# A change to a kernel

A Trainium2 kernel in raw Bass. Each change is traced through the code before it is run; then its result is given, and at the end why.

## The inputs

From the reference program:

~~~python
D_MODEL = 1024
BATCH = 1
SEQ = 512
DEPTH = 1
D_MIX = D_MODEL
N_MIXERS = 4
GROUP_W = D_MIX // N_MIXERS
HEAD_DIM = 64
N_HEADS_G = GROUP_W // HEAD_DIM
SSD_STATE = 128
SSD_CONV = 4
SSD_CHUNK = 128
RWKV_DECAY_LORA = 32
RWKV_A_LORA = 32
RWKV_GATE_LORA = 64
RWKV_GN_EPS = 64e-5
GLA_DK = GROUP_W // 2
GLA_HEAD_K = GLA_DK // N_HEADS_G
GLA_GATE_LORA = 16
GLA_GATE_TAU = 16.0
GLA_CHUNK = 64
MLSTM_CONV = 4
MLSTM_CHUNK = 64
N_EXPERTS = 32
TOP_K = 4
D_EXPERT = D_MODEL
SWIGLU_LIMIT = 7.0
SWIGLU_ALPHA = 1.702
EXPERT_BLOCK = 128
PLE_DIM = 256
DEEPNORM_ALPHA = (2 * DEPTH) ** 0.25
DEEPNORM_BETA = (8 * DEPTH) ** -0.25
LN_EPS = 1e-5
NORM_EPS = 1e-5
SSD_SPLITS = (GROUP_W, GROUP_W, SSD_STATE, SSD_STATE, N_HEADS_G)
RWKV_SPLITS = (GROUP_W, GROUP_W, GROUP_W, RWKV_DECAY_LORA, RWKV_A_LORA, RWKV_GATE_LORA)
GLA_SPLITS = (GLA_DK, GLA_DK, GROUP_W, GLA_GATE_LORA, GROUP_W)
MLSTM_SPLITS = (GROUP_W, GROUP_W, GROUP_W, N_HEADS_G, N_HEADS_G, GROUP_W)
DEPTH_2 = 2
def setup_inputs(seed=0):
    out = dict(first_inputs(seed))
    for name, value in second_inputs(seed + 1).items():
        if name != "x":
            out[name + "_2"] = value
    return out
def setup_inputs(seed=0):
    import zlib
    import numpy as np
    out = dict(_drawn_inputs(seed))
    spreads = {}
    factors = {'mlstm_i_b': 8.0,
     'da_lambda_2': 3.295,
     'da_norm_g_2': 21.443,
     'hg_lb_fwd_2': 8.0,
     'hg_lb_bwd_2': 8.0,
     'hg_norm_g_2': 29.585,
     'conv_b_2': 6.618,
     'mem_2': 3.163,
     'w_mem_kv_2': 3.192}
    for name, (base, spread) in spreads.items():
        noise = np.random.default_rng([zlib.crc32(name.encode()), seed]).standard_normal(out[name].shape)
        drawn = base * np.exp(spread * noise) if base else spread * noise
        out[name] = __import__('jax').numpy.asarray(drawn.astype(out[name].dtype))
    for name, factor in factors.items():
        out[name] = (out[name] * factor).astype(out[name].dtype)
    return out
~~~

## The kernel

This version passes the check below. Parts that the changes do not touch are left out, as marked.

~~~python
from contextlib import ExitStack, contextmanager
import numpy as np
import concourse.bass as bass
from concourse import mybir
F32 = mybir.dt.float32
I32 = mybir.dt.int32
F32R = mybir.dt.float32r
ALU = mybir.AluOpType
ACT = mybir.ActivationFunctionType
AX = mybir.AxisListType
P = 128
S = 512
NT = S // P
D = 1024
# ... lines 15 to 17 left out
FF = 2816
FT = FF // P
# ... lines 20 to 46 left out
def constants():
# ... lines 48 to 59 left out
    quad = (s // 4 == t // 4) & (s <= t)
# ... lines 61 to 138 left out
def stage(nc, *names):
    with ExitStack() as ctx:
        sems = [ctx.enter_context(nc.semaphore(n)) for n in names]
# ... lines 142 to 146 left out
def lasting(nc, *names):
    with ExitStack() as ctx:
        sems = [ctx.enter_context(nc.semaphore(n)) for n in names]
# ... lines 150 to 167 left out
        self.spare, self.last_square, self.ahead = None, None, None
    def sb(self, ctx, name, shape, dtype=F32):
        self.made += 1
        return ctx.enter_context(self.nc.sbuf_tensor(f"{name}_{self.made}", shape, dtype))
# ... lines 172 to 194 left out
def split(K, x, high, low):
    nc = K.nc
    with stage(nc, "high_ready", "low_ready") as (block, high_ready, low_ready):
        @block.scalar
        def _(act):
            for k in range(x.shape[1]):
                nc.scalar.activation(high[:, k, :], x[:, k, :], ACT.Copy).then_inc(high_ready, 1)
        @block.vector
        def _(dve):
            for k in range(x.shape[1]):
                dve.wait_ge(high_ready, k + 1)
                nc.vector.tensor_tensor(low[:, k, :], x[:, k, :], high[:, k, :], ALU.subtract).then_inc(low_ready, 1)
def project(K, w, n_tiles, kt, high, low, n, out, residual=None, alpha=1.0, ring=4):
# ... lines 208 to 210 left out
    with ExitStack() as ctx:
        raw = K.sb(ctx, "w_raw", [P, ring, kt * P])
# ... lines 213 to 215 left out
        with stage(nc, *[f"loaded{r}" for r in range(ring)], "high_ready", "low_ready", "product", "taken") as (block, *sems):
            loaded, (high_ready, low_ready, product, taken) = sems[:ring], sems[ring:]
            @block.sync
            def _(sp):
                for r in range(ring):
                    sp.dma_start(raw[:, r, :], w[r]).then_inc(loaded[r], 16)
                if rounds > 1:
                    with sp.Fori(1, rounds) as i:
                        for r in range(ring):
                            sp.wait_ge(low_ready, (i - 1) * ring + (r + 1))
                            sp.dma_start(raw[:, r, :], w[bass.ds(i * ring + r, 1), :, :].rearrange("a p k -> (a p) k")).then_inc(loaded[r], 16)
            @block.scalar
            def _(act):
                def round_of(i, first):
                    for r in range(ring):
# ... lines 231 to 233 left out
                        nc.scalar.activation(wh[:, r, :], raw[:, r, :], ACT.Copy).then_inc(high_ready, 1)
# ... lines 235 to 239 left out
            def _(dve):
# ... lines 241 to 249 left out
                def round_of(i, first):
                    for r in range(ring):
                        dve.wait_ge(high_ready, i * ring + (r + 1))
                        nc.vector.tensor_tensor(wl[:, r, :], raw[:, r, :], wh[:, r, :], ALU.subtract).then_inc(low_ready, 1)
# ... lines 254 to 263 left out
            def _(pe):
                def round_of(i, first):
                    for r in range(ring):
                        pe.wait_ge(high_ready, i * ring + (r + 1))
# ... lines 268 to 273 left out
                        pe.wait_ge(low_ready, i * ring + (r + 1))
# ... lines 275 to 283 left out
def parts_of(K, x, n=S):
# ... lines 285 to 294 left out
        self.K, self.x, self.m, self.mu, self.var, self.sq = K, x, m, mu, var, sq
# ... lines 296 to 305 left out
        self.K.nc.tensor.matmul(self.mu, weight, total, start=True, stop=True).then_inc(self.shift, 1)
# ... lines 307 to 327 left out
def quarter_sums(K, out, sq, weight=None, stop=False):
# ... lines 329 to 332 left out
class Norm:
    def __init__(self, K, x, gain, bias, mu, spare, sq, root, sems, idle, high=None, low=None):
        self.idle = idle
        self.K, self.x, self.gain, self.bias, self.mu, self.spare, self.sq = K, x, gain, bias, mu, spare, sq
        self.root, self.high, self.low = root, high, low
        (self.mean_ready, self.centred, self.squared, self.var_ready, self.root_ready, self.inverse, self.spread,
         self.scaled, self.biased, self.high_ready, self.low_ready) = sems
# ... lines 340 to 355 left out
        nc, K = self.K.nc, self.K
# ... lines 357 to 388 left out
        nc, K = self.K.nc, self.K
# ... lines 390 to 404 left out
    def act_results(self, act):
        nc = self.K.nc
        for j in range(DT):
# ... lines 408 to 410 left out
            else:
                nc.scalar.activation(self.high[:, j, :], self.x[:, j, :], ACT.Identity, bias=self.bias(j)).then_inc(self.high_ready, 1)
    def act_bias(self, act, j):
        act.wait_ge(self.low_ready, j + 1)
        self.K.nc.scalar.activation(self.x[:, j, :], self.x[:, j, :], ACT.Identity, bias=self.bias(j)).then_inc(self.biased, 1)
    def dve(self, dve, mean_made):
        nc, K, x = self.K.nc, self.K, self.x
# ... lines 418 to 439 left out
    def dve_results(self, dve, centre=None):
        nc, x = self.K.nc, self.x
        dve.wait_ge(self.spread, 1)
        def low_part(j):
            dve.wait_ge(self.high_ready, j + 1)
            nc.vector.scalar_tensor_tensor(self.low[:, j, :], x[:, j, :], self.bias(j), self.high[:, j, :], ALU.add, ALU.subtract).then_inc(self.low_ready, 1)
# ... lines 446 to 510 left out
class MemoryTiles:
    def __init__(self, K, a, mem, raw, wh, wl, out):
        self.nc, self.a, self.mem, self.raw, self.wh, self.wl, self.out = K.nc, a, mem, raw, wh, wl, out
        self.high, self.low, self.count = K.mem_parts[:, 0, :, :], K.mem_parts[:, 1, :, :], 2 * MEM_TILES
    def signals(self, sems):
        self.mem_in, self.split_h, self.split_l = sems[0:3]
        self.loaded, (self.w_high, self.w_low, self.product, self.taken), self.stored = sems[3:5], sems[5:9], sems[9:11]
    def sync_mem(self, sp):
        sp.dma_start(self.mem, self.a["mem_2"]).then_inc(self.mem_in, 16)
    def sync_load(self, sp, t):
        if t >= 2:
            sp.wait_ge(self.w_low, t - 1)
        sp.dma_start(self.raw[t % 2][:, :], self.a["w_mem_kv_2"][t // MEM_TILES][t % MEM_TILES]).then_inc(self.loaded[t % 2], 16)
# ... lines 524 to 546 left out
    def scalar_mem(self, act):
        act.wait_ge(self.mem_in, 16)
        self.nc.scalar.activation(self.high, self.mem, ACT.Copy).then_inc(self.split_h, 1)
    def scalar_high(self, act, t):
# ... lines 551 to 553 left out
        self.nc.scalar.activation(self.wh[t % 2][:, :], self.raw[t % 2][:, :], ACT.Copy).then_inc(self.w_high, 1)
# ... lines 555 to 564 left out
    def vector_low(self, dve, t):
# ... lines 566 to 568 left out
        self.nc.vector.tensor_tensor(self.wl[t % 2][:, :], self.raw[t % 2][:, :], self.wh[t % 2][:, :], ALU.subtract).then_inc(self.w_low, 1)
# ... lines 570 to 1151 left out
def opening(K, a, x, y, U, lora, gate_up, g, bonus, e):
# ... lines 1153 to 1161 left out
    with ExitStack() as c1:
        high = K.sb(c1, "x_high", [P, DT, S], F32R)
        low = K.sb(c1, "x_low", [P, DT, S], F32R)
        raw = K.sb(c1, "w_raw", [P, 2, D])
# ... lines 1166 to 1191 left out
        py, pz, pzt = ([G[:, 2 * f + i, :].rearrange("p (g t) -> p g t", t=64) for i in range(2)] for f in range(3))
# ... lines 1193 to 1215 left out
        with stage(nc, *names) as (block, *sems):
# ... lines 1217 to 1224 left out
            def _(sp):
                sp.dma_start(x[:, 0:4, :], a["x"][:, 0:4, :]).then_inc(x_in0, 16)
                sp.dma_start(raw[:, 0, :], a["w_in"][IN_ORDER[0]]).then_inc(loaded[0], 16)
                sp.dma_start(x[:, 4:8, :], a["x"][:, 4:8, :]).then_inc(x_in1, 16)
                sp.dma_start(raw[:, 1, :], a["w_in"][IN_ORDER[1]]).then_inc(loaded[1], 16)
# ... lines 1230 to 1233 left out
                for n in range(2, U_TILES):
# ... lines 1235 to 1237 left out
                    sp.wait_ge(low_ready, n - 1)
                    sp.dma_start(raw[:, n % 2, :], a["w_in"][IN_ORDER[n]]).then_inc(loaded[n % 2], 16)
                sp.wait_ge(const_in, 64)
            @block.tensor
            def _(pe):
                def tile(n, half=None):
                    o = W[:, n % 2, :]
                    ks = range(DT) if half is None else range(4 * half, 4 * half + 4)
                    if not half:
                        pe.wait_ge(high_ready, n + 1)
# ... lines 1248 to 1255 left out
                    if not half:
                        pe.wait_ge(low_ready, n + 1)
# ... lines 1258 to 1447 left out
            def _(act):
# ... lines 1449 to 1452 left out
                def high_part(n):
                    act.wait_ge(loaded[n % 2], 16 * (n // 2) + 16)
                    if n >= 2:
                        act.wait_ge(product, n - 1)
                    nc.scalar.activation(wh[:, n % 2, :], raw[:, n % 2, :], ACT.Copy).then_inc(high_ready, 1)
# ... lines 1458 to 1567 left out
            def _(dve):
# ... lines 1569 to 1572 left out
                def low_part(n):
                    dve.wait_ge(high_ready, n + 1)
                    nc.vector.tensor_tensor(wl[:, n % 2, :], raw[:, n % 2, :], wh[:, n % 2, :], ALU.subtract).then_inc(low_ready, 1)
# ... lines 1576 to 1792 left out
def arrival(K, a, x, y, gates, kept, saved, gain, bias):
    nc = K.nc
    with ExitStack() as ctx:
        high = K.sb(ctx, "y_high", [P, DT, S], F32R)
        low = K.sb(ctx, "y_low", [P, DT, S], F32R)
        raw = K.sb(ctx, "w_raw", [P, 3, D])
# ... lines 1799 to 1829 left out
        with stage(nc, *names, *NORM_SEMS) as (block, *sems):
# ... lines 1831 to 1840 left out
            def _(sp):
                def weights(n):
                    if n >= 3:
                        sp.wait_ge(w_split_l, n - 2)
                    sp.dma_start(raw[:, n % 3, :], a["w_out"][n]).then_inc(loaded[n % 3], 16)
# ... lines 1846 to 1924 left out
            def _(act):
                def high_part(n):
                    act.wait_ge(loaded[n % 3], 16 * (n // 3) + 16)
                    if n >= 2:
                        act.wait_ge(product, n - 1)
                    nc.scalar.activation(wh[:, n % 2, :], raw[:, n % 3, :], ACT.Copy).then_inc(w_split_h, 1)
# ... lines 1931 to 1947 left out
            def _(dve):
                step = Own(dve, own)
                def low_part(n):
# ... lines 1951 to 1954 left out
                    nc.vector.tensor_tensor(wl[:, n % 2, :], raw[:, n % 3, :], wh[:, n % 2, :], ALU.subtract).then_inc(w_split_l, 1)
                for k in range(DT):
                    dve.wait_ge(y_split_h, k + 1)
                    nc.vector.tensor_tensor(low[:, k, :], y[:, k, :], high[:, k, :], ALU.subtract).then_inc(y_split_l, 1)
                    if k == 1:
                        dve.wait_ge(loaded[0], 16)
                        nc.vector.tensor_copy(wh[:, 0, :], raw[:, 0, :]).then_inc(first_split_h, 1)
# ... lines 1962 to 2001 left out
CW = 2048
SLOTS = P
AHEAD = 2
HELD, RAW = 6, 8
# ... lines 2006 to 2008 left out
PAIRS = 6
FEW, WIDE = 2 * PAIRS, EXPERTS - 2 * PAIRS
UNITS = WIDE + PAIRS
# ... lines 2012 to 2031 left out
def mixture(K, a, x, place_y, gates, kept, saved, gain, shift):
# ... lines 2033 to 2035 left out
    with ExitStack() as ctx:
# ... lines 2037 to 2059 left out
        with ExitStack() as held:
# ... lines 2061 to 2079 left out
            raw = K.sb(held, "raw", [P, HELD, CW])
# ... lines 2081 to 2095 left out
        before = y[:, 0, P:2 * P - EXPERTS].rearrange("p (j e) -> p j e", j=NT - 1)
# ... lines 2097 to 2101 left out
        late = sg[:, 0:P].rearrange("p (j e) -> p j e", j=NT)
        with stage(nc, *[f"loaded{r}" for r in range(RAW)], *[f"more_loaded{r}" for r in range(2 * PARTS)], "pair_gates", "first_mask", "first_placed", "first_high", "picked", "rank_made", "ranks_ready", "order_made", "order_ready", "back_made", "back_ready", "late_mixed", "mask_ready", "placed", "few_ready", "number_ready", "g_high", "copied", "gates_turned",
# ... lines 2104 to 2135 left out
            def _(sp):
# ... lines 2137 to 2173 left out
                sp.wait_ge(used, (UNITS - 1) * CHUNKS + 8)
                for n in range(3):
                    ple.sync_gate(sp, n)
                sp.wait_ge(scattered, (UNITS + PAIRS) * 16)
# ... lines 2178 to 2181 left out
            def _(pool):
# ... lines 2183 to 2238 left out
                pool.wait_ge(scattered, (UNITS + PAIRS) * 16)
# ... lines 2240 to 2392 left out
            def _(act):
                def high_part(n, m):
                    piece, arrived, count = slot_of(n, m)
                    act.wait_ge(arrived, count)
                    if m >= PARTS:
                        act.wait_ge(used, n.at * CHUNKS + (m - PARTS + 1))
                    elif n.behind:
                        act.wait_ge(used, n.at * CHUNKS + ((5, 6, 11, 12)[m] - CHUNKS))
                    elif not n.first:
                        act.wait_ge(used, n.at * CHUNKS + (m - PARTS + 1))
                    nc.scalar.activation(wh[:, m % PARTS, :], piece, ACT.Copy).then_inc(w_high, 1)
# ... lines 2404 to 2474 left out
            def _(dve):
# ... lines 2476 to 2611 left out
                nc.vector.tensor_tensor(late, place, room.unsqueeze(1).to_broadcast([P, NT, EXPERTS]), ALU.is_ge).then_inc(late_ready, 1)
                dve.wait_ge(late_ready, 1)
                nc.vector.tensor_tensor(late, late, ranked, ALU.mult).then_inc(late_ready, 1)
# ... lines 2615 to 2637 left out
                dve.wait_ge(used, UNITS * CHUNKS)
# ... lines 2639 to 2641 left out
class RestOfExperts:
    def __init__(self, K, ctx, sems, over, over_ready, x_in, w, bias, late, out, pu, pd):
        self.nc, self.over, self.over_ready, self.x_in, self.w, self.bias, self.late, self.out, self.pd = K.nc, over, over_ready, x_in, w, bias, late, out, pd
        self.pg, self.pv = pu[:, 0:2, :], pu[:, 2:4, :]
        (self.ones_ready, self.x_loaded, self.loaded, self.up, self.clipped, self.sigmoid, self.value, self.glu, self.down, self.added) = sems
# ... lines 2647 to 2661 left out
    def sync(self, sp, used):
        with self.some(sp):
            sp.wait_ge(used, UNITS * CHUNKS)
            sp.dma_start(self.x[:, :, :], self.x_in).then_inc(self.x_loaded, 16)
            with sp.Fori(0, EXPERTS) as e:
                sp.wait_ge(self.added, e * DT + 2)
                sp.dma_start(self.gate[:, :], self.late[bass.ds(e, 1), :].to_broadcast([P, S])).then_inc(self.loaded, 16)
# ... lines 2669 to 2675 left out
    def tensor(self, pe, y_ready):
        nc, wt = self.nc, self.wt
        with self.some(pe):
            pe.wait_ge(y_ready, UNITS * 2)
# ... lines 2680 to 2712 left out
    def vector(self, dve, used):
        nc, gt, vl, value = self.nc, self.gt, self.vl, self.value
        with self.some(dve):
            dve.wait_ge(used, UNITS * CHUNKS)
# ... lines 2717 to 2742 left out
class Embedding:
    def __init__(self, K, ctx, sems, a, x, gain, bias, acc, bank, mu, spare):
        self.K, self.nc, self.a, self.x, self.acc, self.bank = K, K.nc, a, x, acc, bank
        with ExitStack() as held:
            self.raw = K.sb(held, "w_raw", [P, 3, D])
# ... lines 2748 to 2762 left out
        self.y_in, self.loaded = sems[:NT], sems[NT:NT + 3]
# ... lines 2764 to 2771 left out
    def sync_gate(self, sp, n):
        if n >= 3:
            sp.wait_ge(self.w_split_l, n - 2)
        sp.dma_start(self.raw[:, n % 3, :], self.a["ple_gate_w"][n]).then_inc(self.loaded[n % 3], 16)
# ... lines 2776 to 2779 left out
        K, nc, x, norm, acc, bank = self.K, self.nc, self.x, self.norm, self.acc, self.bank
# ... lines 2781 to 2841 left out
    def scalar(self, act):
        nc, acc, norm = self.nc, self.acc, self.norm
        def high_part(n):
            act.wait_ge(self.loaded[n % 3], 16 * (n // 3) + 16)
            if n >= 2:
                act.wait_ge(self.product, n - 1)
            nc.scalar.activation(self.wh[:, n % 2, :], self.raw[:, n % 3, :], ACT.Copy).then_inc(self.w_split_h, 1)
        for t in range(DT):
            act.wait_ge(self.e_made, t + 1)
            nc.scalar.activation(self.e[:, t, :], acc[t % 2], ACT.Copy).then_inc(self.e_taken, 1)
            if t in (2, 5):
                high_part(t // 3)
# ... lines 2854 to 2856 left out
        for n in range(DT):
# ... lines 2858 to 2861 left out
            if n + 2 < DT:
                high_part(n + 2)
# ... lines 2864 to 2871 left out
    def vector(self, dve):
        nc, x, high, low, g = self.nc, self.x, self.high, self.low, self.g
        def low_part(n):
            dve.wait_ge(self.w_split_h, n + 1)
            nc.vector.tensor_tensor(self.wl[:, n % 2, :], self.raw[:, n % 3, :], self.wh[:, n % 2, :], ALU.subtract).then_inc(self.w_split_l, 1)
# ... lines 2877 to 2898 left out
def first_block(K, a, x, outer):
    nc = K.nc
    with ExitStack() as ctx:
# ... lines 2902 to 2904 left out
        with ExitStack() as c2:
# ... lines 2906 to 2913 left out
            U = K.sb(c2, "U", [P, U_TILES, S])
            K.first = K.sb(c2, "first", [P, FIRST_W])
            gate_up = K.sb(c2, "gate_up", [P, P])
            lora = K.sb(c2, "lora", [P, 256])
            g = K.sb(c2, "g", [P, 2, S])
            bonus = K.sb(c2, "bonus", [P, 2, S])
            e = K.sb(c2, "gla_decay", [P, 2, S])
# ... lines 2921 to 2925 left out
            arrival(K, a, x, y, gates, kept, saved, lambda t: K.col("ln1_g", t), lambda t: K.col("ln1_b", t))
            K.mu = K.ps(outer, "x_mu", [P, S])
            mixture(K, a, x, y, gates, kept, saved, lambda t: K.col("ln2_g", t), lambda t: K.col("ln2_b", t))
# ... lines 2929 to 2934 stand in the diff
QUADS = ["hff", "hfb", "hq", "sums", "z0", "z1", "z2", "att", "vt", "hout", "dq", "dk", "dv"]
TILE_AT = [16, 17, 18, 19, 12, 13, 14, 15, 24, 25, 26, 27, 20, 21, 22, 23] + list(range(12)) + [32, 33, 34, 28, 29, 30, 31, 35]
NTILE = 36
T_FF, T_Q, T_I, T_FB, T_DQ, T_DK, T_DV, T_MX, T_G = 0, 4, 8, 12, 16, 20, 24, 28, 31
OUT_UNITS = [(t, f) for f in (0, 1) for t in range(4)] + [(t, f) for t in range(4, 8) for f in (0, 1)]
def mixers(K, a, layer, x, cs, sn, gain, bias):
    nc = K.nc
    lam_init = 0.8 - 0.6 * float(np.exp(-0.3 * layer))
    share = 1.0 - lam_init
    with ExitStack() as ctx:
        with ExitStack() as c0:
            high = K.sb(c0, "x_high", [P, DT, S], F32R)
            low = K.sb(c0, "x_low", [P, DT, S], F32R)
            raw = K.sb(c0, "w_raw", [P, 3, D])
            wh = K.sb(c0, "w_high", [P, FIRST_TILES, D], F32R)
            wl = K.sb(c0, "w_low", [P, 2, D], F32R)
        with ExitStack() as c1:
# ... lines 2952 to 2956 left out
            quad = {}
            late = {}
            for name in QUADS:
                with ExitStack() as c2:
                    if name == "dq":
                        late["da_parts"] = K.sb(c2, "da_parts", [P, 2, H, S], F32R)
                    if name == "sums":
# ... lines 2964 to 2969 stand in the diff
            ends = K.sb(c1, "ends", [P, H, NT])
            lb = K.sb(c1, "lb", [P, 3, 2, H])
            eps = K.sb(c1, "eps", [P, 2])
# ... lines 2973 to 2983 left out
            kk = [quad["hff"], quad["hfb"]]
            q, b, att, vt, hout = quad["hq"], quad["sums"], quad["att"], quad["vt"], quad["hout"]
            z = [quad["z0"], quad["z1"], quad["z2"]]
            dq, dk, dv = quad["dq"], quad["dk"], quad["dv"]
            dvt, hgate, mx, dout = quad["hff"], quad["hfb"], quad["hq"], quad["sums"]
            prob, mem_kv, mout = quad["z0"], quad["vt"], quad["z1"]
            hsq, hsd, dsq = quad["z1"], quad["z2"][:, 0, :], quad["z2"][:, 0:2, :]
            dsd = quad["z2"][:, 2, :].rearrange("p (h t) -> p h t", t=P)
            xsq = [quad["z0"], quad["z1"]]
            dparts = late["da_parts"]
# ... lines 2994 to 3001 stand in the diff
            mvt = attt[:, 1024:2048].rearrange("p (t c) -> p t c", t=2)
            kv_k = mem_kv[:, 0:2, :].rearrange("p a (h m) -> p (a h) m", m=MEM)
            kv_v = mem_kv[:, 2:4, :].rearrange("p a (h m) -> p (a h) m", m=MEM)
# ... lines 3005 to 3018 left out
            def unit_width(n):
                return D if n < NTILE else 6 * P
            def raw_of(n):
                return ahead[n][0] if n < given else raw[:, n % 3, 0:unit_width(n)]
            def high_of(n):
                return ahead[n][1] if n < given else wh[:, n % 3, 0:unit_width(n)]
# ... lines 3025 to 3037 left out
            names = ["loaded0", "loaded1", "loaded2", "mem_in", "high_ready", "low_ready", "product", "taken", "lam_prod", "lam_sum",
# ... lines 3039 to 3046 left out
            with stage(nc, *names) as (block, *sems):
                (loaded0, loaded1, loaded2, mem_in, high_ready, low_ready, product, taken, lam_prod, lam_sum,
# ... lines 3049 to 3059 left out
                x_low = norm.low_ready
# ... lines 3061 to 3064 left out
                def _(sp):
                    if given:
                        sp.dma_start(raw[:, 0, :], a["w_in_2"][layer][TILE_AT[3]]).then_inc(loaded[0], 16)
                        sp.dma_start(raw[:, 1, :], a["w_in_2"][layer][TILE_AT[4]]).then_inc(loaded[1], 16)
                        sp.dma_start(raw[:, 2, :], a["w_in_2"][layer][TILE_AT[5]]).then_inc(loaded[2], 16)
                    for n in range(2 * given, NTILE + len(OUT_UNITS)):
                        if n >= 3:
                            sp.wait_ge(low_ready, n - 2)
                        if n >= NTILE:
                            t, f = OUT_UNITS[n - NTILE]
                            src = a["w_out_2"][layer][t][:, f * 6 * P:(f + 1) * 6 * P]
                        else:
                            src = a["w_in_2"][layer][TILE_AT[n]]
                        sp.dma_start(raw[:, n % 3, 0:unit_width(n)], src).then_inc(loaded[n % 3], 16)
                        if n == 1 and layer == 0:
                            sp.dma_start(pos[:, :], a["positions_2"].to_broadcast([P, S])).then_inc(positions_in, 16)
# ... lines 3081 to 3090 stand in the diff
                        pool.wait_ge(low_ready, given)
                    nc.gpsimd.memset(att[:, :, :], 0.0).then_inc(cleared, 1)
                    pool.wait_ge(chunk_done, 4)
                    nc.gpsimd.memset(att[:, :, :], 0.0).then_inc(cleared, 1)
                @block.tensor
                def _(pe):
                    def room_for(n):
                        if n >= 31:
                            pe.wait_ge(taken, n)
                        elif n >= 2:
                            pe.wait_ge(taken, n - 1)
                    def tile(n, half=None):
                        o = bank_of(n)
                        ks = range(DT) if half is None else range(4 * half, 4 * half + 4)
                        if not half:
                            pe.wait_ge(high_ready, n + 1 - given)
# ... lines 3107 to 3111 left out
                        if not half:
                            pe.wait_ge(low_ready, n + 1)
# ... lines 3114 to 3118 left out
                    def first_tiles():
                        for k in range(DT):
                            c = slice(k * P, (k + 1) * P)
                            pe.wait_ge(norm.high_ready, k + 1)
                            for n in range(FIRST_TILES):
                                if k == 0 and n >= given:
                                    pe.wait_ge(high_ready, n + 1)
                                nc.tensor.matmul(bank_of(n), high_of(n)[:, c], high[:, k, :], start=(k == 0), stop=False)
                            pe.wait_ge(x_low, k + 1)
                            for n in range(FIRST_TILES):
                                nc.tensor.matmul(bank_of(n), high_of(n)[:, c], low[:, k, :], start=False, stop=False)
                        for n in range(FIRST_TILES):
                            pe.wait_ge(low_ready, n + 1)
# ... lines 3132 to 3285 left out
                    def turn_mem(t):
# ... lines 3287 to 3289 left out
                        else:
                            pe.wait_ge(mem_in, 16)
# ... lines 3292 to 3297 left out
                    def d_means(heads):
                        pe.wait_ge(d_squared, heads[-1] + 1)
                        if heads[0] == 0:
                            pe.wait_ge(taken, NTILE)
# ... lines 3302 to 3313 left out
                    def out_unit(i, between=None):
                        n = NTILE + i
                        t, f = OUT_UNITS[i]
                        o = L[:, t % 4, :]
                        pe.wait_ge(high_ready, n + 1 - given)
                        if f == 0:
# ... lines 3320 to 3323 left out
                            elif t in (0, 2):
# ... lines 3325 to 3335 left out
                        pe.wait_ge(low_ready, n + 1)
# ... lines 3337 to 3340 left out
                    def mem_scores(n):
                        h, j = steps[n]
                        if j == 0:
                            pe.wait_ge(taken, (30, 30, 31, NTILE)[h])
                        if n == 0:
                            pe.wait_ge(mem_in, 16)
# ... lines 3347 to 3368 left out
                    if layer:
# ... lines 3370 to 3375 left out
                    for n in range(FIRST_TILES, 10):
# ... lines 3377 to 3465 left out
                    for i in range(4, len(OUT_UNITS)):
                        if i == len(OUT_UNITS) - 3:
                            early.pe_shift(pe, dv[:, 0, :])
                        out_unit(i, squares if i == len(OUT_UNITS) - 1 else None)
                    early.pe_offset(pe, 7)
                @block.scalar
                def _(act):
                    def high_part(n):
                        act.wait_ge(loaded[n % 3], 16 * ((n - given) // 3) + 16)
                        if n >= 3:
                            act.wait_ge(product, n - 2)
# ... lines 3477 to 3483 stand in the diff
                        func = ACT.Sigmoid if n < T_Q else ACT.Copy
                        scale = 0.125 if T_DQ <= n < T_DK else P ** -0.5 if T_MX <= n < T_G or n == NTILE - 1 else 1.0
                        nc.scalar.activation(destination[n], bank_of(n), func, scale=scale).then_inc(taken, 1)
                    def after(n):
                        take(n)
                        high_part(n + 3)
# ... lines 3490 to 3572 left out
                    if layer:
# ... lines 3574 to 3577 left out
                    for n in range(given, FIRST_TILES):
                        high_part(n)
# ... lines 3580 to 3586 left out
                    if layer == 0:
# ... lines 3588 to 3699 left out
                    high_part(NTILE + 3)
# ... lines 3701 to 3705 left out
                    high_part(NTILE + 4)
                    act.wait_ge(d_normed, H)
                    y_high(dout[:, 3, :], 11)
                    for i in range(5, len(OUT_UNITS)):
                        high_part(NTILE + i)
                    early.act_warm(act)
                    for j in (0, 1):
                        early.act_square(act, j)
                    next_part(0)
                    next_part(1)
# ... lines 3716 to 3721 stand in the diff
                def _(dve):
                    step = Own(dve, own)
                    def low_part(n):
                        if n >= given:
                            dve.wait_ge(high_ready, n + 1 - given)
                        if n >= 2:
                            dve.wait_ge(product, n - 1)
                        nc.vector.tensor_tensor(wl[:, n % 2, 0:unit_width(n)], raw_of(n), high_of(n), ALU.subtract).then_inc(low_ready, 1)
# ... lines 3730 to 3744 left out
                    def clamp(d):
# ... lines 3746 to 3751 left out
                        if layer:
# ... lines 3753 to 3844 left out
                    def rope(i):
                        o = (dq if i < 4 else dk)[:, i % 4, :]
                        if i == 0 and layer == 0:
# ... lines 3848 to 3875 left out
                    def h_norm(h):
                        dve.wait_ge(h_spread, h + 1)
                        nc.vector.scalar_tensor_tensor(hout[:, h, :], hout[:, h, :], K.col("hg_norm_g_2", layer), L[:, h, :], ALU.mult, ALU.mult).then_inc(h_normed, 1)
# ... lines 3879 to 3886 left out
                    def d_norm(h):
                        dve.wait_ge(d_spread, h + 1)
                        spread = acc[:, 0, :] if h < 3 else X1[:, :]
                        nc.vector.scalar_tensor_tensor(dout[:, h, :], dout[:, h, :], K.col("da_norm_g_2", layer), spread, ALU.mult, ALU.mult).then_inc(d_normed, 1)
# ... lines 3891 to 3893 left out
                    def out_take(t):
                        dve.wait_ge(product, NTILE + OUT_UNITS.index((t, 1)) + 1)
                        dve.wait_ge(norm.biased, t + 1)
                        nc.vector.scalar_tensor_tensor(x[:, t, :], x[:, t, :], ALPHA2, L[:, t % 4, :], ALU.mult, ALU.add).then_inc(w_taken, 1)
                    lf = K.col("da_lambda_2", 4 * layer, 64, 4).rearrange("p (a b) -> p a b", b=2)
# ... lines 3899 to 3903 left out
                    if layer:
# ... lines 3905 to 3909 left out
                    if layer == 0:
# ... lines 3911 to 3914 left out
                    if layer == 0:
                        rope_turns()
                    low_part(3)
                    if layer == 0:
                        rope_rest()
                    low_part(4)
                    if layer == 0:
# ... lines 3922 to 4024 left out
                    for n in range(16):
# ... lines 4026 to 4048 left out
                        if n == 14:
# ... lines 4050 to 4052 left out
                            low_part(NTILE + 2)
                    d_recip(1)
                    low_part(NTILE + 3)
# ... lines 4056 to 4059 left out
                    low_part(NTILE + 4)
                    d_norm(3)
                    y_low(dout[:, 3, :], 11, 11)
                    for i in range(5, len(OUT_UNITS)):
                        low_part(NTILE + i)
                        if i == len(OUT_UNITS) - 2:
# ... lines 4066 to 4070 left out
                        elif OUT_UNITS[i - 1][1]:
                            out_take(OUT_UNITS[i - 1][0])
                            early.add(dve, dv[:, 0, :], OUT_UNITS[i - 1][0], w_taken)
                    for t in range(2, 6):
                        early.dve_centre(dve, t)
                    for t in (6, 7):
                        dve.wait_ge(product, NTILE + OUT_UNITS.index((t, 1)) + 1)
                        early.dve_take(dve, t, L[:, t % 4, :])
            K.last_square = kk[1][:, 3, :]
            K.ahead = list(zip(next_raw, next_high))
def feed_forward(K, a, layer, x, gain, bias):
    nc = K.nc
    w_up, w_down = a["w_up_2"][layer], a["w_down_2"][layer]
    wcol, bcol = COLS["conv_w_2"][0] + 3 * 2 * FT * layer, COLS["conv_b_2"][0] + 2 * FT * layer
    PART = FT // 2
    UP = 2 * FT
    UNITS = UP + 2 * DT
    with ExitStack() as ctx:
# ... lines 4089 to 4092 left out
        hh = K.sb(ctx, "h_high", [P, FT, S], F32R)
        hl = K.sb(ctx, "h_low", [P, FT, S], F32R)
        raw = K.sb(ctx, "w_raw", [P, 3, PART * P])
        whs = K.sb(ctx, "w_high", [P, 2 * D + PART * P], F32R)
        wl = K.sb(ctx, "w_low", [P, 2, PART * P], F32R)
        with ExitStack() as c1:
            next_cv = K.sb(c1, "ahead", [P, 2, D], F32R)
# ... lines 4100 to 4104 left out
        with stage(nc, "loaded0", "loaded1", "loaded2", "high_ready", "low_ready", "product", "centre", "sides", "silu", "full", "done",
                   "done_low", "taken", *EARLY_SEMS, *NORM_SEMS) as (block, *sems):
            loaded = sems[:3]
            high_ready, low_ready, product, centre, sides, silu, full, done, done_low, taken = sems[3:13]
            norm = Norm(K, x, gain, bias, K.mu[:, :], K.spare[:, :], None, cv[:, 0, 0:P], sems[13 + len(EARLY_SEMS):], ps[:, 0, 0, :], high, low)
            early = Early(K, x, 7, K.mu[:, :], K.spare[:, :], lambda j: sq[:, j, :], sems[13:13 + len(EARLY_SEMS)])
            ahead = K.ahead
            next_high = [next_cv[:, 0, :], next_cv[:, 1, :], whs[:, PART * P:PART * P + D]]
            following = FIRST_TILES if layer == 0 else 0
# ... lines 4114 to 4129 stand in the diff
                    elif u < UP:
                        src = w_up[u // 2][:, u % 2 * DT * P:(u % 2 + 1) * DT * P]
                    else:
                        t, f = (u - UP) // 2, u % 2
                        src = w_down[t][:, f * PART * P:(f + 1) * PART * P]
                    sp.dma_start(raw[:, u % 3, 0:width(u)], src).then_inc(loaded[u % 3], 16)
            @block.tensor
            def _(pe):
                def up_low(u):
                    o = ps[:, u // 2 % 2, u % 2, :]
                    pe.wait_ge(low_ready, u + 1)
                    for k in range(DT):
                        c = slice(k * P, (k + 1) * P)
                        mm = nc.tensor.matmul(o, wl[:, u % 2, c], high[:, k, :], start=False, stop=(k == DT - 1))
                    mm.then_inc(product, 1)
                def first_up():
# ... lines 4146 to 4163 stand in the diff
                        nc.tensor.matmul(o, wh(u)[:, c], low[:, k, :], start=False, stop=False)
                    up_low(u)
                def down(t, f, between=None):
                    u, o = UP + 2 * t + f, acc[:, t % 2, :]
                    if t >= 2 and f == 0:
# ... lines 4169 to 4175 stand in the diff
                        nc.tensor.matmul(o, wh(u)[:, c], hl[:, f * PART + k, :], start=False, stop=False)
                    if between is not None:
                        between()
                    pe.wait_ge(low_ready, u + 1)
# ... lines 4180 to 4184 left out
                    early.pe_shift(pe, total[:, :])
                def squares():
                    early.pe_start(pe)
                    for j in range(DT - 1):
# ... lines 4189 to 4195 stand in the diff
                    down(t, 1, squares if t == DT - 1 else None)
                early.pe_offset(pe, DT - 1)
# ... lines 4198 to 4212 stand in the diff
                def middle(n, g):
                    act.wait_ge(product, 2 * n + g + 1)
                    o = n + FT * g
                    nc.scalar.activation(cv[:, g, :], ps[:, n % 2, g, :], ACT.Identity, bias=K.cols[:, bcol + o:bcol + o + 1],
                                         scale=K.cols[:, wcol + 2 * FT + o:wcol + 2 * FT + o + 1]).then_inc(centre, 1)
# ... lines 4218 to 4227 stand in the diff
                    act.wait_ge(sides, n * 4 + 4)
                    nc.scalar.activation(sg[:, :], cv[:, 0, :], ACT.Silu).then_inc(silu, 1)
                    act.wait_ge(full, n + 1)
                    nc.scalar.activation(hh[:, n, :], sg[:, :], ACT.Copy).then_inc(done, 1)
                for u in range(UP + 2, UNITS):
                    high_part(u)
                early.act_warm(act)
                for i in range(following - 1):
                    next_part(i)
                for j in range(DT - 1):
                    early.act_square(act, j)
                if following:
                    next_part(2)
                early.act_square(act, DT - 1)
# ... lines 4242 to 4249 stand in the diff
                def left(n, g):
                    dve.wait_ge(centre, 2 * n + g + 1)
                    o = wcol + n + FT * g
                    nc.vector.scalar_tensor_tensor(cv[:, g, 1:S], ps[:, n % 2, g, 0:S - 1], K.cols[:, o:o + 1], cv[:, g, 1:S],
                                                   ALU.mult, ALU.add).then_inc(sides, 1)
                def right(n, g):
                    dve.wait_ge(sides, 4 * n + 2 * g + 1)
                    o = wcol + 4 * FT + n + FT * g
                    nc.vector.scalar_tensor_tensor(cv[:, g, 0:S - 1], ps[:, n % 2, g, 1:S], K.cols[:, o:o + 1], cv[:, g, 0:S - 1],
                                                   ALU.mult, ALU.add).then_inc(sides, 1)
                def take(t):
                    dve.wait_ge(product, UP + 2 * t + 2)
# ... lines 4262 to 4266 left out
                for n in range(FT):
# ... lines 4268 to 4280 left out
                for t in range(DT):
                    if t:
                        low_part(UP + 2 * t)
                        take(t - 1)
                        low_part(UP + 2 * t + 1)
# ... lines 4286 to 4289 left out
                dve.wait_ge(product, UNITS)
                early.dve_take(dve, DT - 1, acc[:, (DT - 1) % 2, :])
        K.last_square = sq[:, DT - 1, :]
        K.ahead = [(raw[:, i, 0:D], next_high[i]) for i in range(FIRST_TILES)]
def second_block(K, a, x, out):
    with ExitStack() as ctx:
        cs = K.sb(ctx, "cs", [P, S])
        sn = K.sb(ctx, "sn", [P, S])
        K.spare = K.ps(ctx, "x_var", [P, S])
        for layer in range(2):
            first = (lambda t: K.col("ln_in_g_2", t), lambda t: K.col("ln_in_b_2", t))
            later = (lambda t: K.col("ln2_g_2", t), lambda t: K.col("ln2_b_2", t))
            mixers(K, a, layer, x, cs, sn, *(later if layer else first))
            feed_forward(K, a, layer, x, lambda t: K.col("ln1_g_2", 8 * layer + t), lambda t: K.col("ln1_b_2", 8 * layer + t))
# ... lines 4304 to 4311 left out
def lay_out(i):
    i = {k: np.asarray(v) for k, v in i.items()}
    rw = i["router_w"][0]
    return {
# ... lines 4316 to 4328 left out
        "w_up_2": np.ascontiguousarray(i["w_up_2"].reshape(2, DT, P, 2, FT, P).transpose(0, 4, 2, 3, 1, 5)).reshape(2, FT, P, 2 * D),
# ... lines 4330 to 4346 left out
        K = Kit(nc, const, cols)
        K.mem_parts = mem_parts
# ... lines 4349 to 4361 left out
~~~

## The check

Each version is built for the chip and then run in the instruction-level simulator with its race detector on. The run must end, and the outputs must be finite and agree with the reference within bounds. A version can fail by a data race, a semaphore race, a deadlock, NaN or inf, wrong values, a read of memory that it has not written, or a refusal by the build. The simulator fills memory that was never written with NaN and refuses most reads of bytes that still belong to an earlier tile.

## Change 1, to the kernel above

~~~diff
--- before.py
+++ after.py
@@ -2929,6 +2929,7 @@
         c1.close()
 MIX_TILES = 12
 FIRST_TILES = 3
+FIRST_UNITS = 4
 TWO_PI_HI = 6.28125
 TWO_PI_LO = float(2 * np.pi - 6.28125)
 ROUND = 1.5 * 2.0 ** 23
@@ -2964,6 +2965,8 @@
                         late["ahead_0"] = K.sb(c2, "ahead", [P, 2, D], F32R)
                     if name == "z0":
                         late["ahead_1"] = K.sb(c2, "ahead", [P, 2, D], F32R)
+                    if name == "z2":
+                        late["ahead_2"] = K.sb(c2, "ahead", [P, D], F32R)
                     if name == "dv":
                         late["positions"] = K.sb(c2, "positions", [P, S], I32)
                 quad[name] = K.sb(c1, name, [P, H, S])
@@ -2994,8 +2997,8 @@
             ahead, given = K.ahead, 0 if K.ahead is None else FIRST_TILES
             queries = quad["hq"][:, :, :].rearrange("p h s -> p (h s)")
             totals = quad["sums"][:, :, :].rearrange("p h s -> p (h s)")
-            next_raw = [queries[:, 0:D], queries[:, D:2 * D], totals[:, 0:D]]
-            next_high = [late["ahead_0"][:, 1, :], late["ahead_1"][:, 0, :], late["ahead_1"][:, 1, :]]
+            next_raw = [queries[:, 0:D], queries[:, D:2 * D], totals[:, 0:D], quad["z1"][:, 2:4, :].rearrange("p h s -> p (h s)")]
+            next_high = [late["ahead_0"][:, 1, :], late["ahead_1"][:, 0, :], late["ahead_1"][:, 1, :], late["ahead_2"][:, :]]
             pos, angle, turns = late["positions"], dk[:, 0, :], dk[:, 1, :]
             attt = att[:, :, :].rearrange("p h s -> p (h s)")
             pT = attt[:, 0:1024].rearrange("p (a t q) -> p a t q", a=2, q=P)
@@ -3081,10 +3084,10 @@
                         if n == T_MX + 3:
                             sp.wait_ge(chunk_done, 8)
                             sp.dma_start(mem_kv[:, :, :].rearrange("p h (a m) -> p (h a) m", m=MEM), a["mem_kv"][layer]).then_inc(mem_in, 16)
-                    for u in range(FIRST_TILES):
+                    for u in range(FIRST_UNITS):
                         n = NTILE + len(OUT_UNITS) + u
-                        sp.wait_ge(low_ready, n - 2)
-                        sp.dma_start(next_raw[u], a["w_up_2"][layer][u // 2][:, u % 2 * D:(u % 2 + 1) * D]).then_inc(loaded[n % 3], 16)
+                        sp.wait_ge(low_ready, min(n - 2, NTILE + len(OUT_UNITS)))
+                        sp.dma_start(next_raw[u], a["w_up_2"][layer][u // 2][:, u % 2 * D:(u % 2 + 1) * D]).then_inc(mem_in if u == 3 else loaded[n % 3], 16)
                 @block.gpsimd
                 def _(pool):
                     if given:
@@ -3477,7 +3480,10 @@
                         nc.scalar.activation(high_of(n), raw_of(n), ACT.Copy).then_inc(high_ready, 1)
                     def next_part(u):
                         n = NTILE + len(OUT_UNITS) + u
-                        act.wait_ge(loaded[n % 3], 16 * ((n - given) // 3) + 16)
+                        if u == 3:
+                            act.wait_ge(mem_in, 32)
+                        else:
+                            act.wait_ge(loaded[n % 3], 16 * ((n - given) // 3) + 16)
                         nc.scalar.activation(next_high[u], next_raw[u], ACT.Copy)
                     def take(n):
                         act.wait_ge(product, n + 1)
@@ -3716,6 +3722,7 @@
                     for j in range(2, 6):
                         early.act_square(act, j)
                     next_part(2)
+                    next_part(3)
                     for j in (6, 7):
                         early.act_square(act, j)
                 @block.vector
@@ -4114,16 +4121,18 @@
             def width(u):
                 return DT * P if u < UP or u >= UNITS else PART * P
             def raw_of(u):
-                return ahead[u][0] if u < FIRST_TILES else raw[:, u % 3, 0:width(u)]
+                return ahead[u][0] if u < FIRST_UNITS else raw[:, u % 3, 0:width(u)]
             def wh(u):
-                if u < FIRST_TILES:
+                if u < FIRST_UNITS:
                     return ahead[u][1]
                 at = u % 3 * D if u < UP else (2 * D, 0)[u % 2]
                 return whs[:, at:at + width(u)]
+            def landed(u):
+                return 16 * (u // 3 - (1 if u % 3 == 0 else 0))
             @block.sync
             def _(sp):
-                for u in range(FIRST_TILES, UNITS + following):
-                    if u >= 6:
+                for u in range(FIRST_UNITS, UNITS + following):
+                    if u >= FIRST_UNITS + 3:
                         sp.wait_ge(low_ready, u - 2)
                     if u >= UNITS:
                         src = a["w_in_2"][layer + 1][TILE_AT[u - UNITS]]
@@ -4146,18 +4155,18 @@
                     for k in range(DT):
                         c = slice(k * P, (k + 1) * P)
                         pe.wait_ge(norm.high_ready, k + 1)
-                        for u in range(FIRST_TILES):
+                        for u in range(FIRST_UNITS):
                             nc.tensor.matmul(ps[:, u // 2 % 2, u % 2, :], wh(u)[:, c], high[:, k, :], start=(k == 0), stop=False)
                         pe.wait_ge(norm.low_ready, k + 1)
-                        for u in range(FIRST_TILES):
+                        for u in range(FIRST_UNITS):
                             nc.tensor.matmul(ps[:, u // 2 % 2, u % 2, :], wh(u)[:, c], low[:, k, :], start=False, stop=False)
-                    for u in range(FIRST_TILES):
+                    for u in range(FIRST_UNITS):
                         up_low(u)
                 def up(n, g):
                     u, o = 2 * n + g, ps[:, n % 2, g, :]
                     if n >= 2 and g == 0:
                         pe.wait_ge(sides, 4 * (n - 1))
-                    pe.wait_ge(high_ready, u + 1 - FIRST_TILES)
+                    pe.wait_ge(high_ready, u + 1 - FIRST_UNITS)
                     for k in range(DT):
                         c = slice(k * P, (k + 1) * P)
                         nc.tensor.matmul(o, wh(u)[:, c], high[:, k, :], start=(k == 0), stop=False)
@@ -4169,7 +4178,7 @@
                         pe.wait_ge(taken, t - 1)
                     if t == 0:
                         pe.wait_ge(done_low, (f + 1) * PART)
-                    pe.wait_ge(high_ready, u + 1 - FIRST_TILES)
+                    pe.wait_ge(high_ready, u + 1 - FIRST_UNITS)
                     for k in range(PART):
                         c = slice(k * P, (k + 1) * P)
                         nc.tensor.matmul(o, wh(u)[:, c], hh[:, f * PART + k, :], start=(f == 0 and k == 0), stop=False)
@@ -4189,7 +4198,7 @@
                         early.pe_square(pe, j)
                 norm.pe_early(pe, K.last_square, sg[:, :])
                 first_up()
-                for u in range(FIRST_TILES, UP):
+                for u in range(FIRST_UNITS, UP):
                     up(u // 2, u % 2)
                 for t in range(DT):
                     down(t, 0, shift if t == DT - 1 else None)
@@ -4198,15 +4207,15 @@
             @block.scalar
             def _(act):
                 def high_part(u):
-                    act.wait_ge(loaded[u % 3], 16 * (u // 3))
+                    act.wait_ge(loaded[u % 3], landed(u))
                     if u > UP:
                         act.wait_ge(product, u - 1)
-                    else:
+                    elif u >= FIRST_UNITS + 3:
                         act.wait_ge(product, u - 2)
                     nc.scalar.activation(wh(u), raw_of(u), ACT.Copy).then_inc(high_ready, 1)
                 def next_part(i):
                     u = UNITS + i
-                    act.wait_ge(loaded[u % 3], 16 * (u // 3))
+                    act.wait_ge(loaded[u % 3], landed(u))
                     if i == 2:
                         act.wait_ge(product, UNITS - 1)
                     nc.scalar.activation(next_high[i], raw[:, u % 3, 0:D], ACT.Copy)
@@ -4218,10 +4227,12 @@
                 norm.act_early(act, sg[:, :])
                 norm.act_results(act)
                 for n in range(FT):
-                    if n < FT - 1:
+                    if n == 0:
+                        high_part(FIRST_UNITS)
+                    elif 1 < n < FT - 1:
                         high_part(2 * n + 3)
                     middle(n, 0)
-                    high_part(2 * n + 4 if n < FT - 1 else UP + 1)
+                    high_part(FIRST_UNITS + 1 if n == 0 else 2 * n + 4 if n < FT - 1 else UP + 1)
                     middle(n, 1)
                     if n < DT:
                         norm.act_bias(act, n)
@@ -4242,8 +4253,8 @@
             @block.vector
             def _(dve):
                 def low_part(u):
-                    if u >= FIRST_TILES:
-                        dve.wait_ge(high_ready, u + 1 - FIRST_TILES)
+                    if u >= FIRST_UNITS:
+                        dve.wait_ge(high_ready, u + 1 - FIRST_UNITS)
                     if u >= 2:
                         dve.wait_ge(product, u - 1)
                     nc.vector.tensor_tensor(wl[:, u % 2, 0:width(u)], raw_of(u), wh(u), ALU.subtract).then_inc(low_ready, 1)
~~~

### Trace

1. Hunks in order.
 - `FIRST_UNITS = 4` is a new constant.
 - `late["ahead_2"]`, [P, D] F32R, is allocated and freed just before quad `z2`.
 - `next_raw` gains `z1[:, 2:4, :]` and `next_high` gains `ahead_2`.
 - The sync tail loads four units. Its wait becomes `min(n - 2, 52)`, and the fourth load signals `mem_in`.
 - `next_part(3)` waits `mem_in` 32 and is called after `next_part(2)`.
 - In `feed_forward`, `raw_of`, `wh`, `landed`, the sync range, `first_up`, the `high_ready` offsets in `up`, `down` and `low_part`, the `high_part` waits and the scalar schedule move from 3 units to 4.

2. Space and legality. `ahead_2` takes 4 KiB and its stack closes before `z2` takes 8 KiB at the same place, so it covers `z2[:, 0:2, :]` and nothing grows. The source for u=3 is `w_up_2[layer][1][:, 1024:2048]`, [P, 1024]. The destination `z1[:, 2:4, :]` merges to 1024 contiguous floats. ACT Copy writes F32R, as for the other three. These are legal.

3. Sync tail. `OUT_UNITS` has 8 + 8 = 16 entries, so units run 0..51 and `low_ready` ends at 52. u=0..3 give n=52..55, with waits 50, 51, 52, 52. Without the `min`, u=3 would want 53 and never get it. That is closed by `min(n - 2, NTILE + len(OUT_UNITS))`.

4. Semaphore of the fourth load. n=55 has slot 1, and so does n=52, so sharing `loaded[1]` would put two DMAs in flight on one semaphore. The Trainium skill's DMA page warns that a wait can then be filled by the wrong DMA's partial increments. The diff uses `mem_in` instead. Can the new 16 meet an old `pe.wait_ge(mem_in, 16)`? The old DMA is the only printed one on it. PE passes its waits in `mem_scores` and `turn_mem` before the output units. The new DMA follows `low_ready` 52, and `low_part(51)` waits `product` 50, which PE makes after those waits. So the first 16 is complete and consumed before the second begins, and 32 means both. This closes by that chain. The loads for u=0..2 keep their counts: with given 0, slot 1 holds n=1,4,...,52, 18 loads or 288, and 16*17+16 = 288.

5. Who still uses `z1[:, 2:4, :]`? It is `z[1]`, `mout`, `hsq` and `xsq[1]`. `mout` is read into parts by ACT and DVE. The last mixed part, `y_low(dout[:, 3, :], 11, 11)`, precedes `low_part(NTILE + 5)`, and ACT's `y_high` precedes its `high_part`. `low_ready` 52 follows both. `hsq` belongs to head norms and `z[1]` to the level and chunk products, which come before.
 Could the late `early.act_square(act, 6)` write there through `xsq`? `K.last_square = kk[1][:, 3, :]` puts square 7 in `hfb`. `next_high[1]` and `[2]` occupy `z0`, which is `xsq[0]`, while squares are live. So the squares are indicated in `kk`; the lambda itself is left out.

6. Who still uses `z2[:, 0:2, :]`? `dsq` and `hsd` are read by PE for the head norms, before `d_norm(3)`, which precedes `low_part(NTILE + 5)`. ACT writes it after `mem_in` 32, hence after `low_ready` 52. That is ordered. `next_part(3)` stands before squares 6 and 7, and its DMA needs nothing from them, so there is no cycle.

7. Survival into `feed_forward`. `hh` and `hl` take 44 KiB each, then `raw` 16.5 KiB. The allocations at its head are left out. If they are `x_high` and `x_low` (32 KiB), then `hh` is 32..76, `hl` 76..120, and `raw` starts at 120 KiB from the common base. With 68 KiB before the quads, `z1[:, 2:4]` is 112..116 and `z2[:, 0:2]` is 116..120. They fall on `hl` tiles 18 to 21, written at n=18 and later, long after `first_up`. The immediate DMAs to `raw` miss them. The exact bases are in left-out lines. The sizes fit with nothing to spare.

8. Loads. Sync starts at u=4; 4, 5, 6 go to slots 1, 2, 0 without a wait. u=7 rewrites slot 1 after `low_ready` 5, so unit 4 is split. ACT's own read of it was before that. `landed`: u=4, 5 → 16; u=6 → 16*(2-1) = 16; u=7 → 32; u=9 → 32 (6, 9); u=60 → 16*19, with 6..60 being 19 loads; u=61 → 320, with 4..61 being 20. All match.

9. High slots. u=4, 5, 6 use `whs` slots 1, 2, 0 for the first time, so the missing product wait loses nothing. u=7 waits `product` 5, unit 4's products. u=44 waits 42, freeing slot 2 (unit 41). u=45 waits 44, freeing units 42 and 43. Units 0..3 use `ahead`.

10. Scalar schedule. n=0: 4, then 5. n=1: only 6. n=2: 7, 8. n=20: 43, 44. n=21: 45. Then 46..59. Each appears once and in order, so `high_ready` = u-3 for unit u, which equals `u + 1 - FIRST_UNITS`.

11. PE. `first_up` adds bank `ps[:, 1, 1, :]`. Norm's idle bank is `ps[:, 0, 0, :]` and its others are `mu` and `spare`, so no accumulation meets. It starts with k=0 `start=True` and ends in `up_low(3)`. Then `up(2, 0)` waits `sides` 4, which is pair 0.

12. Is there a cycle in the low parts? `low_part(2)` waits `product` 1 and `low_part(3)` waits `product` 2. PE gives these from `up_low(0)` and `up_low(1)`, which need only low parts 0 and 1. `up_low(3)` needs `low_ready` 4. `middle(0, 0)` needs `product` 1. The calls of DVE in its n loop are partly left out but unchanged. High parts 4 and 5 now come no later than before, and 6 keeps its place. Unit 3 no longer needs ACT. No wait comes to need work that stands behind it, so no cycle forms. `wl[:, 1]` for unit 3 is free after `product` 2.

13. Hand-over to layer 1. `K.ahead` is rebuilt from `FIRST_TILES` with raw slots 60%3, 61%3, 62%3 = 0, 1, 2, and `given` stays 3. This is consistent.

14. Weighing. No fault follows from the printed lines. The riskiest access is the DMA into `z1[:, 2:4, :]` with the copy into `z2`. It is ordered by the `low_ready` 52 wait, and its survival rests on the address arithmetic of step 7, partly unprinted. The expected outcome is a pass.

Verdict before the run: it passes the check (chance of passing: 84 in 100).

### Result

The version passed the check. It also gave the right result on a Trainium2 chip.

## Why change 1 passed

A near version failed with a semaphore race:

~~~text
SemaphoreRace: SP (I-9835) increments semaphore 101:loaded1 from 288 to 304 and is not ordered after Activation (I-13291)'s wait for it >= 288, which can be met by SP (I-9829) (incremented it to 288) and also by this update: on hardware the wait may pass after either.
~~~

From that version to this one:

~~~diff
--- before.py
+++ after.py
@@ -3088,5 +3088,5 @@
                         n = NTILE + len(OUT_UNITS) + u
                         sp.wait_ge(low_ready, min(n - 2, NTILE + len(OUT_UNITS)))
-                        sp.dma_start(next_raw[u], a["w_up_2"][layer][u // 2][:, u % 2 * D:(u % 2 + 1) * D]).then_inc(loaded[n % 3], 16)
+                        sp.dma_start(next_raw[u], a["w_up_2"][layer][u // 2][:, u % 2 * D:(u % 2 + 1) * D]).then_inc(mem_in if u == 3 else loaded[n % 3], 16)
                 @block.gpsimd
                 def _(pool):
@@ -3481,5 +3481,8 @@
                     def next_part(u):
                         n = NTILE + len(OUT_UNITS) + u
-                        act.wait_ge(loaded[n % 3], 16 * ((n - given) // 3) + 16)
+                        if u == 3:
+                            act.wait_ge(mem_in, 32)
+                        else:
+                            act.wait_ge(loaded[n % 3], 16 * ((n - given) // 3) + 16)
                         nc.scalar.activation(next_high[u], next_raw[u], ACT.Copy)
                     def take(n):
~~~

The place that breaks most easily is the completion signal of the fourth look-ahead load. With `FIRST_UNITS = 4` and `n = NTILE + len(OUT_UNITS) + u`, u=0 gives n=52 and u=3 gives n=55. Both have n % 3 = 1. In the near version both loads increment `loaded[1]`, and nothing makes the second wait until the first has landed or Activation has passed its wait for the first. In layer 0 slot 1 holds n=1, 4, ..., 52, which is 18 loads, so `next_part(0)` waits for 288. The message names exactly that: SP raises `loaded1` from 288 to 304, unordered after Activation's wait for >= 288.

The passing version sends u=3 to `mem_in` and lets `next_part(3)` wait for `mem_in` 32. The earlier printed user of `mem_in` contributes 16 and is waited for at 16. The fourth load is issued only after `low_ready` reaches 52. `low_part(51)` waits for `product` 50, which PE reaches after its `mem_in` waits, if the calls of `turn_mem` and `mem_scores`, in left-out lines, stand before the last output units.

The deciding rule is in the message: a wait must not be satisfiable by an unordered later increment. The DMA page adds the hardware reason: two DMAs in flight on one semaphore can fill each other's count. The chip run of this version also gave the right result.

The trace in hindsight. The forecast was right. Step 4 decided it: it found that n=52 and n=55 share slot 1, recounted 288, and closed the reuse of `mem_in` through `low_ready` 52. The near version's message confirms that hazard.

In step 5 the claim that `low_ready` 52 follows both holds for the printed `y_high` and `y_low`. Its placing of the squares in `kk` is an inference from `K.last_square`, since the lambda is left out, and the step says so.

Steps 5, 6 and 7 rested on left-out lines: the square buffers, the head-norm reads, and the bases of `hh`, `hl` and `raw`. Step 12 relied on partly left-out DVE calls. The pass settles these doubts for the simulator, including that the look-ahead data survives until its first reads.

To carry over. When a look-ahead ring gains one more load than it has semaphores, check whether the extra DMA lands on a semaphore where neither the previous wait nor the increments it counts are ordered before it, and if it borrows another semaphore, that all earlier increments there, or the waits that count them, are finished.
